# A change to a kernel

A Trainium2 kernel in raw Bass. Each change is traced through the code before it is run; then its result is given, and at the end why.

## The inputs

From the reference program:

~~~python
D_MODEL = 1024
BATCH = 1
SEQ = 1024
DEPTH = 1
DEC_BATCH = 1
DEC_SEQ = 512
PAST_LEN = 128
N_META = 16
GRID_W = 64
HEAD_DIM = 64
NA_HEADS = 8
NA_WIDTH = NA_HEADS * HEAD_DIM
NA_MAX_KH = 8
NA_KW = 16
DIFF_HEADS = 4
DIFF_WIDTH = DIFF_HEADS * 2 * HEAD_DIM
MIX_WIDTH = NA_WIDTH + DIFF_WIDTH
PROJ_WIDTH = 3 * NA_WIDTH + 3 * DIFF_WIDTH
Q_BLOCK = 128
ROPE_THETA = 10000.0
N_EXPERTS = 16
EC_CAPACITY_FACTOR = 2
D_FF_EXPERT = 2048
RMS_EPS = 1e-6
SUBLN_EPS = 1e-5
kernel_name = 'hymba_na_diffattn_ec_encoder'
_drawn_inputs = setup_inputs
def setup_inputs(seed: int = 0) -> dict:
    key = jax.random.key(seed)
    ks = jax.random.split(key, 20)
    f32 = jnp.float32
    nrm = lambda k, shape, s: jax.random.normal(k, shape, f32) * s
    return {
        'x_prompt': nrm(ks[0], (BATCH, SEQ, D_MODEL), 1.0),
        'x_sample': nrm(ks[1], (DEC_BATCH, DEC_SEQ, D_MODEL), 1.0),
        'meta_tokens': nrm(ks[2], (N_META, D_MODEL), 1.0),
        'norm_mix': 1.0 + nrm(ks[3], (DEPTH, D_MODEL), 0.01),
        'w_in': nrm(ks[4], (DEPTH, D_MODEL, PROJ_WIDTH), D_MODEL ** -0.5),
        'na_rpb': nrm(ks[5], (DEPTH, NA_HEADS, 2 * NA_MAX_KH - 1, 2 * NA_KW - 1), 0.02),
        'na_meta_bias': nrm(ks[6], (DEPTH, NA_HEADS, N_META), 0.02),
        'lambda_q1': nrm(ks[7], (DEPTH, HEAD_DIM), 0.1),
        'lambda_k1': nrm(ks[8], (DEPTH, HEAD_DIM), 0.1),
        'lambda_q2': nrm(ks[9], (DEPTH, HEAD_DIM), 0.1),
        'lambda_k2': nrm(ks[10], (DEPTH, HEAD_DIM), 0.1),
        'diff_subln': 1.0 + nrm(ks[11], (DEPTH, 2 * HEAD_DIM), 0.01),
        'w_out': nrm(ks[12], (DEPTH, MIX_WIDTH, D_MODEL), MIX_WIDTH ** -0.5),
        'norm_ffn': 1.0 + nrm(ks[13], (DEPTH, D_MODEL), 0.01),
        'w_router': nrm(ks[14], (DEPTH, D_MODEL, N_EXPERTS), D_MODEL ** -0.5),
        'w_gate': nrm(ks[15], (DEPTH, N_EXPERTS, D_MODEL, D_FF_EXPERT), D_MODEL ** -0.5),
        'w_up': nrm(ks[16], (DEPTH, N_EXPERTS, D_MODEL, D_FF_EXPERT), D_MODEL ** -0.5),
        'w_down': nrm(ks[17], (DEPTH, N_EXPERTS, D_FF_EXPERT, D_MODEL), D_FF_EXPERT ** -0.5),
        'final_norm': 1.0 + nrm(ks[18], (D_MODEL,), 0.01),
    }
def setup_inputs(seed=0):
    import zlib
    import numpy as np
    out = dict(_drawn_inputs(seed))
    spreads = {}
    factors = {'norm_mix': 4.65,
     'na_rpb': 8.0,
     'na_meta_bias': 8.0,
     'lambda_k1': 14.103,
     'lambda_q2': 5.126,
     'lambda_k2': 8.0,
     'diff_subln': 6.807,
     'norm_ffn': 4.663,
     'final_norm': 33.461,
     'lambda_q1': 4.076}
    for name, (base, spread) in spreads.items():
        noise = np.random.default_rng([zlib.crc32(name.encode()), seed]).standard_normal(out[name].shape)
        drawn = base * np.exp(spread * noise) if base else spread * noise
        out[name] = __import__('jax').numpy.asarray(drawn.astype(out[name].dtype))
    for name, factor in factors.items():
        out[name] = (out[name] * factor).astype(out[name].dtype)
    return out
~~~

## The kernel

This version passes the check below. Parts that the changes do not touch are left out, as marked.

~~~python
from contextlib import ExitStack
import numpy as np
import concourse.bass as bass
from concourse import mybir
f32 = mybir.dt.float32
f32r = mybir.dt.float32r
u32 = mybir.dt.uint32
ALU = mybir.AluOpType
ACT = mybir.ActivationFunctionType
AX = mybir.AxisListType
P = 128
D = 1024
KD = D // P
N_META = 16
GRID_W = 64
DH = 64
NA_HEADS = 8
N_PROMPT, N_SAMPLE = 1024, 512
N_REAL = N_PROMPT + N_SAMPLE
FULL = N_REAL // P
# ... lines 21 to 23 left out
PT = N_PROMPT // P
# ... lines 25 to 27 left out
N_EXP = 16
D_FF = 2048
CAP_P = 2 * (N_PROMPT + N_META) // N_EXP
CAP_S = 2 * (N_SAMPLE + N_META) // N_EXP
SLOTS = CAP_P + CAP_S
HS = SLOTS // 2
KH, KW = 8, 16
MASKED = -1e30
RMS_EPS, SUB_EPS = 1e-6, 1e-5
# ... lines 37 to 44 stand in the diff
        for t in range(FULL):
            first, tiles = (0, PT) if t < PT else (PT, FULL - PT)
            i = t - first
            k0 = min(max(i - 2, 0), tiles - 4)
            ninth = first + k0 + 4 if 2 <= i <= tiles - 3 else None
            out.append((a, t, P, first + k0, ninth, 2 * k0 - 2 * i + KH - 1))
# ... lines 51 to 57 left out
class Chain:
    def __init__(self, sem):
        self.sem, self.base, self.n, self.total = sem, 0, 0, 0
# ... lines 61 to 66 left out
    def mark(self, ins):
        ins.then_inc(self.sem, 1)
        self.n += 1
    def settle(self, eng):
        eng.wait_ge(self.sem, self.base + self.n)
# ... lines 72 to 74 left out
def build(nc, x_all, w_in, w_out, w_router, w_gate, w_up, w_down, rpb, meta_bias, lambdas, vecs,
# ... lines 76 to 79 left out
    COFF = 2 * KW - 1
    bias_h = nc.dram_tensor("column_bias", (GRID_W, NA_HEADS, ROFF, GRID_W), f32, kind="Internal")
    bias_d = bias_h.ap()
    ctx = ExitStack()
    with ctx:
# ... lines 85 to 87 left out
        def at(name, shape, off, dt=f32):
# ... lines 89 to 99 left out
        R = Region(start)
        ident = R("ident", [P, P])
        vec = R("vec", [P, 3 * KD])
        lam4 = R("lam4", [P, 4, DH])
        neglam = R("neglam", [P, 1])
# ... lines 105 to 113 left out
        ssum = R("ssum", [P, 4, 2])
        rec = R("rec", [P, 4, 2])
# ... lines 116 to 123 stand in the diff
        R = Region(const_end)
        hT = R("hT", [P, KD, NTOK])
        mix = R("mix", [P, NT, D])
# ... lines 127 to 136 left out
        R = Region(kind_off)
# ... lines 138 to 143 left out
        R = Region(kind_off)
# ... lines 145 to 148 left out
        e_df = R("e_df", [P, 2, 2, N_PROMPT + N_META])
# ... lines 150 to 152 left out
        R = Region(after_mix)
# ... lines 154 to 156 left out
        R = Region(const_end)
# ... lines 158 to 160 left out
        R = Region(kind_off)
# ... lines 162 to 168 left out
        R = Region(after_mix)
# ... lines 170 to 172 left out
        lg_e = R("lg_e", [P, 2, N_EXP])
        lg_a = R("lg_a", [P, 2, N_EXP])
        top_v = R("top_v", [48, 136])
        top_i = R("top_i", [48, 136], u32)
        top_f = R("top_f", [48, 136])
        top_m = R("top_m", [48, 136])
        slot_r = R("slot_r", [N_EXP, SLOTS])
# ... lines 180 to 197 stand in the diff
        yo = R("yo", [P, 2, D])
        junk3 = R("junk3", [P, 2, D])
        ps = ctx.enter_context(nc.psum_tensor("ps", [P, 8 * 512], f32))
        BANK = 512
        def sem(name):
            return ctx.enter_context(nc.semaphore(name))
# ... lines 204 to 218 left out
        df_s, df_m, df_e, df_c = sem("df_s"), sem("df_m"), sem("df_e"), sem("df_c")
# ... lines 220 to 227 left out
        ss2_ready, ms2_ready, rstd2_ready = sem("ss2_ready"), sem("ms2_ready"), sem("rstd2_ready")
        xn2_ready, h2_ready, h2_evac = sem("xn2_ready"), sem("h2_ready"), sem("h2_evac")
# ... lines 230 to 244 stand in the diff
        y_out = [sem(f"y_out{b}") for b in range(2)]
# ... lines 246 to 251 stand in the diff
        DF = diff_steps()
        NS, DS = len(NA), len(DF)
# ... lines 254 to 260 left out
        def _(sp):
            sp.dma_start(ident[:, :], ident_in).then_inc(const_in, 16)
            sp.dma_start(vec[:, :], vecs).then_inc(const_in, 16)
# ... lines 264 to 266 left out
            with sp.Fori(0, PAIRS) as i:
                for b in range(2):
                    sp.wait_ge(xn_ready, 2 * i)
                    sp.dma_start(xt[:, b, :], x_all[bass.ds((2 * i + b) * P, P), :]).then_inc(x_in[b], 16)
# ... lines 271 to 274 left out
            for n in range(flat // (P * 960)):
                dst = bass.AP(tensor=bias_h, offset=n * P * 960, ap=[[960, P], [1, 960]])
# ... lines 277 to 284 left out
            for c, n, ws in runs:
                first_off = ws - c + KW - 1
                src = bass.AP(tensor=rpb.tensor, offset=first_off, ap=[[COFF, hr], [1, KW]])
                dst = bass.AP(tensor=bias_h, offset=c * row + ws, ap=[[GRID_W, hr], [1, KW]])
                if n > 1:
                    src = bass.AP(tensor=rpb.tensor, offset=first_off, ap=[[0, n], [COFF, hr], [1, KW]])
                    dst = bass.AP(tensor=bias_h, offset=c * row + ws, ap=[[row + 1, n], [GRID_W, hr], [1, KW]])
# ... lines 292 to 313 left out
            with sp.Fori(0, UNITS) as u:
# ... lines 315 to 319 left out
                for src, dst in ((q_raw, q_swp), (k_raw, k_swp)):
                    for g in range(4):
                        o = g ^ 1
                        sp.dma_start(dst[32 * g:32 * g + 32, :], src[32 * o:32 * o + 32, :]).then_inc(swp_in, 16)
# ... lines 324 to 327 left out
            with sp.Fori(0, PAIRS) as i:
                for b in range(2):
                    sp.wait_ge(x2_ready, 2 * i)
                    sp.dma_start(xr[:, b, :], x_all[bass.ds((2 * i + b) * P, P), :]).then_inc(xr_in[b], 16)
                for b in range(2):
                    sp.wait_ge(x2_ready, 2 * i + b + 1)
                    sp.dma_start(acc_d[bass.ds((2 * i + b) * P, P), :], x2[:, b, :]).then_inc(x2_out[b], 16)
                for b in range(2):
                    sp.wait_ge(xn2_ready, 2 * i + b + 1)
                    sp.dma_start(h_d[bass.ds((2 * i + b) * P, P), :], xn2[:, b, :]).then_inc(xn2_out[b], 16)
            sp.dma_start(xr[0:TAIL, 0, :], x_all[N_REAL:NTOK, :]).then_inc(xr_in[0], 16)
            sp.wait_ge(x2_ready, FULL + 1)
            sp.dma_start(acc_d[N_REAL:NTOK, :], x2[0:TAIL, 0, :]).then_inc(x2_out[0], 16)
            sp.wait_ge(xn2_ready, FULL + 1)
# ... lines 342 to 358 stand in the diff
                             acc_d[2 * n * P:(2 * n + 2) * P, :].rearrange("(t p) d -> p t d", p=P)).then_inc(xf_in[n], 16)
            with sp.Fori(0, PAIRS) as i:
                for b in range(2):
                    sp.wait_ge(y3, 2 * i + b + 1)
                    sp.dma_start(y[bass.ds((2 * i + b) * P, P), :], yo[:, b, :]).then_inc(y_out[b], 16)
# ... lines 364 to 366 left out
        def _(act):
            own = Chain(act_own)
            def copy(out, in_, scale=1.0):
                return act.activation(out, in_, ACT.Copy, scale=scale)
# ... lines 371 to 382 left out
            def evac_qk(base, q_dst, k_dst):
                for n in range(8):
                    c, which = n // 2, n % 2
                    act.wait_ge(pj_ready, base + n + 1)
                    src = ps[:, (6 + n % 2) * BANK:(6 + n % 2) * BANK + QCH]
                    dst = (q_dst, k_dst)[which]
                    copy(dst[:, c * QCH:(c + 1) * QCH], src, DH ** -0.5 if which == 0 else 1.0).then_inc(qk_evac, 1)
            with act.Fori(0, UNITS) as u:
                evac_qk(u * 12, qT, kT)
                for s in range(NS + 2):
                    if s >= 2:
                        n = s - 2
                        a, t, rows, k0, ninth, _ = NA[n]
# ... lines 396 to 411 left out
            with act.Fori(0, UNITS) as u:
# ... lines 413 to 415 left out
                for s in range(DS + 3):
# ... lines 417 to 434 left out
                    if 0 <= s - 3 < DS:
                        n = s - 3
                        t, rows, keep, k0, kt = DF[n]
# ... lines 438 to 443 left out
            def c_pair(i, bs, rows):
# ... lines 445 to 447 left out
                for b in bs:
# ... lines 449 to 455 left out
                    copy(xn2[0:rows, b, :], x2[0:rows, b, :], rstd[0:rows, b, :]).then_inc(xn2_ready, 1)
                for b in bs:
                    act.wait_ge(lg_max, 2 * i + b + 1)
                    act.wait_ge(affT_ready, 2 * i)
                    act.activation(lg_e[0:rows, b, :], ps[0:rows, (4 + 2 * b) * BANK:(4 + 2 * b) * BANK + N_EXP], ACT.Exp,
                                   bias=nmax[0:rows, b, 0:1], accum_out=ssum[0:rows, b, 0:1]).then_inc(lg_exp, 1)
                for b in bs:
                    act.wait_ge(affT_ready, 2 * i + b + 1)
                    off = (4 + 2 * b) * BANK + 128
                    copy(aff_all[:, bass.ds((2 * i + b) * P, rows)], ps[0:N_EXP, off:off + rows]).then_inc(affT_evac, 1)
            def tile_of(i, b):
                return bass.ds(2 * i + b, 1)
# ... lines 468 to 521 stand in the diff
                    act.wait_ge(rstd3, 2 * n)
                    act.activation(junk3[:, b, :], xf[:, 2 * n + b, :], ACT.Square, accum_out=ms2[:, b, :]).then_inc(ss3, 1)
        @block.vector
        def _(dve):
# ... lines 526 to 538 left out
            def a_tiles(i, bs, rows):
# ... lines 540 to 547 left out
                for b in bs:
                    dve.wait_ge(xT_ready, 2 * i + b + 1)
                    src = ps[:, 2 * b * BANK:(2 * b + 2) * BANK].rearrange("p (k r) -> p k r", r=P)
# ... lines 551 to 619 left out
            with dve.Fori(0, UNITS) as u:
# ... lines 621 to 630 left out
                for t0, nt, rows in ((0, FULL, P), (FULL, 1, TAIL)):
                    src = ps[0:rows, 0:2 * BANK].rearrange("p (c n) -> p c n", c=2)
# ... lines 633 to 635 left out
                dve.sem_inc(df_msn, 1)
# ... lines 637 to 642 left out
                for s in range(DS + 4):
                    if 0 <= s - 2 < DS:
                        n = s - 2
                        t, rows, keep, k0, kt = DF[n]
# ... lines 647 to 649 left out
                        if kt > 4:
                            dve.tensor_copy(et_df[:, n % 2, 4 * P:8 * P].rearrange("p (j r) -> p j r", r=P)[:, :, 0:rows],
# ... lines 652 to 657 stand in the diff
                        if s >= 2:
                            dve.wait_ge(df_e, 2 * (u * DS + s - 1))
                        dve.tensor_copy(e_df[0:rows, s % 2, :, kt * P:w], nsm[0:rows, :, t * N_META:(t + 1) * N_META])
                        for c in range(2):
                            dve.wait_ge(df_s, 2 * (u * DS + s) + c + 1)
                            dve.tensor_scalar(e_df[0:rows, s % 2, c, 0:kt * P],
                                              ps[0:rows, 2 * c * BANK:2 * c * BANK + kt * P], -1.0,
                                              nmm[0:rows, c, t:t + 1], ALU.mult, ALU.min,
                                              accum_out=nmax[0:rows, s % 2, c:c + 1]).then_inc(df_m, 1)
                    if 0 <= s - 3 < DS:
                        n = s - 3
                        t, rows, keep, k0, kt = DF[n]
                        dve.wait_ge(df_o, u * DS + n + 1)
                        if n == DS - 1:
                            dve.wait_ge(df_sq, u * DS + n)
# ... lines 673 to 692 stand in the diff
            dve.tensor_scalar(ms_d[:, :, :], ms_d[:, :, :], 1.0 / (P * keep2), SUB_EPS / keep2, ALU.mult, ALU.add).then_inc(sub_ms, 1)
            own.mark(dve.memset(aff[:, :], -1.0))
            own.settle(dve)
            dve.wait_ge(sub_rstd, 1)
            own.flat()
            def c_pair(i, bs, rows):
                for b in bs:
                    dve.wait_ge(mT_ready, 2 * i)
                    t = bass.ds(2 * i + b, 1)
                    dve.tensor_tensor(mixs[0:rows, b, NA_W:D].rearrange("p (h f) -> p h f", f=P),
# ... lines 703 to 705 left out
                                      ALU.mult).then_inc(mixs_d, 1)
                for b in bs:
                    dve.wait_ge(mT_ready, 2 * i + b + 1)
                    src = ps[:, 2 * b * BANK:(2 * b + 2) * BANK].rearrange("p (k r) -> p k r", r=P)
# ... lines 710 to 722 left out
                for b in bs:
                    dve.wait_ge(h2_ready, 2 * i + b + 1)
                    dve.wait_ge(lg_ready, 2 * i)
                    src = ps[:, 2 * b * BANK:(2 * b + 2) * BANK].rearrange("p (k r) -> p k r", r=P)
# ... lines 727 to 750 left out
            for r in range(-(-CAP_P // 8)):
                top = top_v[:, 8 * r:8 * r + 8]
                own.mark(dve.max(top, aff[:, :]))
                own.settle(dve)
                own.mark(dve.max_index(top_i[:, 8 * r:8 * r + 8], top, aff[:, :]))
                own.mark(dve.match_replace(aff[:, :], top, aff[:, :], -1.0))
                own.settle(dve)
# ... lines 758 to 840 stand in the diff
                    dve.wait_ge(ss3, 2 * i + b + 1)
                    dve.tensor_scalar(ms2[:, b, :], ms2[:, b, :], 1.0 / D, RMS_EPS, ALU.mult, ALU.add).then_inc(ms3, 1)
                for b in range(2):
                    dve.wait_ge(rstd3, 2 * i + b + 1)
                    dve.wait_ge(y_out[b], 16 * i)
                    dve.scalar_tensor_tensor(out=yo[:, b, :], in0=xf[:, bass.ds(2 * i + b, 1), :].rearrange("p o d -> p (o d)"),
                                             scalar=rstd[:, b, :], in1=g_fin[:, :], op0=ALU.mult,
                                             op1=ALU.mult).then_inc(y3, 1)
        @block.tensor
        def _(pe):
# ... lines 851 to 1015 left out
            def c_pair(i, bs, rows):
# ... lines 1017 to 1046 left out
                for b in bs:
                    pe.wait_ge(lg_aff, 2 * i + b + 1)
                    off = (4 + 2 * b) * BANK + 128
                    pe.transpose(ps[0:N_EXP, off:off + rows], lg_a[0:rows, b, :], ident[0:rows, 0:rows]).then_inc(affT_ready, 1)
            with pe.Fori(0, PAIRS) as i:
# ... lines 1052 to 1054 left out
            for n, src in enumerate((slot_r, slot_g)):
                for hh in range(2):
# ... lines 1057 to 1139 stand in the diff
                return pool.tensor_tensor(out, in_, expo, ALU.pow)
            pool.wait_ge(consts_dve, 1)
            def stats(i, bs, rows, ready, src, done):
                for b in bs:
                    pool.wait_ge(ready, 2 * i + b + 1)
                    rsqrt(rstd[0:rows, b, :], src[0:rows, b, :], half_neg[0:rows, 0:1]).then_inc(done, 1)
# ... lines 1146 to 1151 left out
            with pool.Fori(0, PAIRS) as i:
# ... lines 1153 to 1155 left out
            for b in range(2):
                full = 16 * (PAIRS + (1 - b))
# ... lines 1158 to 1164 stand in the diff
                apart(pool)
                for hh in range(2):
# ... lines 1167 to 1187 stand in the diff
def kernel(**inputs):
    import concourse.bacc as bacc
# ... lines 1190 to 1192 left out
    meta_pos = np.arange(N_META)
# ... lines 1194 to 1223 left out
~~~

## The check

Each version is built for the chip and then run in the instruction-level simulator with its race detector on. The run must end, and the outputs must be finite and agree with the reference within bounds. A version can fail by a data race, a semaphore race, a deadlock, NaN or inf, wrong values, a read of memory that it has not written, or a refusal by the build. The simulator fills memory that was never written with NaN and refuses most reads of bytes that still belong to an earlier tile.

## Change 1, to the kernel above

~~~diff
--- before.py
+++ after.py
@@ -37,8 +37,12 @@
 LAMBDA_INIT = 0.2
 QCH = NTOK // 4
 FCH = 256
-NCH = D_FF // FCH
-FT = FCH // P
+NF = D_FF // P
+PIECE = KD * FCH
+GU = 2 * D_FF // FCH
+PIECES = GU + KD
+NRAW, NW = 4, 6
+LEAD = 4
 def na_steps():
     out = []
     for a in range(2):
@@ -116,8 +120,8 @@
         gate_cur = R("gate_cur", [HS, 2])
         e_sq = R("e_sq", [P, 2, P])
         sr = R("sr", [P, 2, 1])
-        idxT = R("idxT", [HS, 2, N_EXP + 1], u32)
-        gateT = R("gateT", [HS, 2, N_EXP + 1])
+        idxT = R("idxT", [HS, 2, N_EXP], u32)
+        gateT = R("gateT", [HS, 2, N_EXP])
         idx_gather = R("idx_gather", [HS, 2], u32)
         idx_scatter = R("idx_scatter", [HS, 2], u32)
         const_end = R.off
@@ -180,18 +184,19 @@
         slot_g = R("slot_g", [N_EXP, SLOTS])
         assert R.off <= kind_off - 2 * NT * UNITS * 4 - 64
         R = Region(const_end)
-        raw = R("raw", [P, 2, 3, 2048])
-        w_hi = R("w_hi", [P, 2, 3, 2048], f32r)
-        w_lo = R("w_lo", [P, 2, 3, 2048], f32r)
+        raw = R("raw", [P, NRAW, PIECE])
+        w_hi = R("w_hi", [P, NW, PIECE], f32r)
+        w_lo = R("w_lo", [P, NW, PIECE], f32r)
         xg = R("xg", [HS, 2, D])
-        xe_hi = R("xe_hi", [P, KD, SLOTS], f32r)
-        xe_lo = R("xe_lo", [P, KD, SLOTS], f32r)
+        xe = R("xe", [P, KD, 2, SLOTS], f32r)
+        hid = R("hid", [P, NF, 2, SLOTS], f32r)
+        part = R("part", [P, 2, 2, SLOTS])
+        gusum = R("gusum", [P, 2, 2, SLOTS])
+        sil = R("sil", [P, 2, SLOTS])
+        hf = R("hf", [P, 2, SLOTS])
+        y_part = R("y_part", [P, 2, SLOTS])
         yT = R("yT", [P, KD, SLOTS])
         ye = R("ye", [HS, 2, D])
-        sil = R("sil", [P, 2, SLOTS])
-        hf = R("hf", [P, 2, SLOTS])
-        a_hi = R("a_hi", [P, 2, FT, SLOTS], f32r)
-        a_lo = R("a_lo", [P, 2, FT, SLOTS], f32r)
         R = Region(const_end)
         g_fin = R("g_fin", [P, D])
         xf = R("xf", [P, FULL, D])
@@ -230,15 +235,15 @@
         lg_ready, lg_max, lg_exp, lg_aff = sem("lg_ready"), sem("lg_max"), sem("lg_exp"), sem("lg_aff")
         affT_ready, affT_evac = sem("affT_ready"), sem("affT_evac")
         slots_ready, slotT_ready, idx_ready = sem("slots_ready"), sem("slotT_ready"), sem("idx_ready")
-        raw_in = [[sem(f"raw_in{b}{j}") for j in range(3)] for b in range(2)]
-        hi_done, lo_done, dn_used = sem("hi_done"), sem("lo_done"), sem("dn_used")
+        raw_in = [sem(f"raw_in{b}") for b in range(NRAW)]
+        hi_done, lo_done = sem("hi_done"), sem("lo_done")
         idx_cp, gather_in = sem("idx_cp"), sem("gather_in")
         xgT_ready, xe_hi_done, xe_lo_done = sem("xgT_ready"), sem("xe_hi_done"), sem("xe_lo_done")
-        gu_ready, silu_done, act_f, act_hi, act_lo = (sem("gu_ready"), sem("silu_done"), sem("act_f"),
-                                                       sem("act_hi"), sem("act_lo"))
-        y_ready, yT_a, yT_d, yt_ready = sem("y_ready"), sem("yT_a"), sem("yT_d"), sem("yt_ready")
+        gu_ready, part_done, sum_done, silu_done = sem("gu_ready"), sem("part_done"), sem("sum_done"), sem("silu_done")
+        hf_done, hid_hi, hid_lo = sem("hf_done"), sem("hid_hi"), sem("hid_lo")
+        dn_ready, ypart_done, yT_done, yt_ready = sem("dn_ready"), sem("ypart_done"), sem("yT_done"), sem("yt_ready")
         ye_a, ye_d, gate_cp = sem("ye_a"), sem("ye_d"), sem("gate_cp")
-        idx_sc, scatter_out = sem("idx_sc"), sem("scatter_out")
+        idx_sc, scatter_out, added = sem("idx_sc"), sem("scatter_out"), sem("added")
         g_in = sem("g_in")
         xf_in = [sem(f"xf_in{n}") for n in range(FULL // 2)]
         ss3, ms3, rstd3, y3 = sem("ss3"), sem("ms3"), sem("rstd3"), sem("y3")
@@ -246,6 +251,13 @@
         block = ctx.enter_context(nc.Block())
         passed = {e.engine: sem(f"passed_{n}") for n, e in
                   (("act", nc.scalar), ("dve", nc.vector), ("pe", nc.tensor), ("pool", nc.gpsimd))}
+        def freed(eng, e, n):
+            if n < NW:
+                eng.wait_ge(dn_ready, KD * e + n + PIECES - NW - GU + 1)
+            elif n < GU + NW:
+                eng.wait_ge(gu_ready, NF * e + 2 * ((n - NW) // 2) + 2)
+            else:
+                eng.wait_ge(dn_ready, KD * e + n - NW - GU + 1 + KD)
         def apart(eng):
             eng.sem_inc(passed[eng.engine], 1)
         NA = na_steps()
@@ -342,17 +354,19 @@
             sp.dma_start(h_d[N_REAL:NTOK, :], xn2[0:TAIL, 0, :]).then_inc(xn2_out[0], 16)
             sp.wait_ge(lg_ready, NT)
             with sp.Fori(0, N_EXP) as e:
-                for c in range(NCH):
-                    b = c % 2
-                    sp.wait_ge(lo_done, 3 * NCH * e + 3 * (c + 1))
-                    for j, w in ((0, w_gate), (1, w_up)):
-                        sp.dma_start(raw[:, b, j, :].rearrange("p (k f) -> p k f", f=FCH),
-                                     w[bass.ds(e, 1), :, c * FCH:(c + 1) * FCH]
-                                     .rearrange("o (k p) f -> p (o k) f", p=P)).then_inc(raw_in[b][j], 16)
-                    sp.dma_start(raw[:, b, 2, :].rearrange("p (m n) -> p m n", n=D),
-                                 w_down[bass.ds(e, 1), c * FCH:(c + 1) * FCH, :]
-                                 .rearrange("o (m p) n -> p (o m) n", p=P)).then_inc(raw_in[b][2], 16)
-            sp.wait_ge(scatter_out, 32 * N_EXP)
+                one = bass.ds(e, 1)
+                for n in range(PIECES):
+                    sp.wait_ge(lo_done, PIECES * e + n + 1)
+                    if n < GU:
+                        c = n // 2
+                        src = (w_gate, w_up)[n % 2][one, :, c * FCH:(c + 1) * FCH].rearrange("o (k p) f -> p (o k) f", p=P)
+                        dst = raw[:, n % NRAW, :].rearrange("p (k f) -> p k f", f=FCH)
+                    else:
+                        c = n - GU
+                        src = w_down[one, :, c * P:(c + 1) * P].rearrange("o (m p) n -> p (o m) n", p=P)
+                        dst = raw[:, n % NRAW, :].rearrange("p (m n) -> p m n", n=P)
+                    sp.dma_start(dst, src).then_inc(raw_in[n % NRAW], 16)
+            sp.wait_ge(added, N_EXP + 1)
             sp.dma_start(g_fin[:, :], final_norm.partition_broadcast(P)).then_inc(g_in, 16)
             for n in range(PAIRS):
                 sp.dma_start(xf[:, 2 * n:2 * n + 2, :],
@@ -468,54 +482,60 @@
             with act.Fori(0, PAIRS) as i:
                 c_pair(i, (0, 1), P)
             c_pair(PAIRS, (0,), TAIL)
-            def split_hi(e, c, j):
-                f = e * NCH + c
-                b = c % 2
-                act.wait_ge(raw_in[b][j], 16 * (e * (NCH // 2) + c // 2) + 16)
-                if j == 2:
-                    act.wait_ge(dn_used, f + 1)
-                else:
-                    act.wait_ge(gu_ready, FT * f)
-                copy(w_hi[:, b, j, :], raw[:, b, j, :]).then_inc(hi_done, 1)
-            def silu(e, c):
-                f = e * NCH + c
-                for m in range(FT):
-                    n = FT * f + m
-                    act.wait_ge(gu_ready, n + 1 + FT)
-                    act.wait_ge(act_f, n)
-                    off = (4 + m) * BANK
-                    act.activation(sil[:, m, :], ps[:, off:off + SLOTS], ACT.Silu).then_inc(silu_done, 1)
-                for m in range(FT):
-                    n = FT * f + m
-                    act.wait_ge(act_f, n + 2)
-                    act.wait_ge(dn_used, f + 1)
-                    copy(a_hi[:, c % 2, m, :], hf[:, m, :]).then_inc(act_hi, 1)
+            def split_hi(e, n):
+                e, n = (e + 1, n - PIECES) if n >= PIECES else (e, n)
+                act.wait_ge(raw_in[n % NRAW], 16 * (e * (PIECES // NRAW) + n // NRAW) + 16)
+                freed(act, e, n)
+                copy(w_hi[:, n % NW, :], raw[:, n % NRAW, :]).then_inc(hi_done, 1)
+            def hidden_hi(e, m):
+                i = NF * e + m
+                act.wait_ge(hf_done, i + 1)
+                act.wait_ge(dn_ready, KD * e + KD)
+                copy(hid[:, m, 0, :], hf[:, m % 2, :]).then_inc(hid_hi, 1)
             def xe_hi_part(turn):
                 for k in range(KD):
                     act.wait_ge(xgT_ready, turn * (KD // 2) + k // 2 + 1)
-                    off = (6 + (k // 2) % 2) * BANK + (k % 2) * SLOTS
-                    copy(xe_hi[:, k, :], ps[:, off:off + SLOTS], vec[:, KD + k:KD + k + 1]).then_inc(xe_hi_done, 1)
-            act.sem_inc(act_hi, 1)
+                    off = (k // 2) * BANK + (k % 2) * SLOTS
+                    copy(xe[:, k, 0, :], ps[:, off:off + SLOTS], vec[:, KD + k:KD + k + 1]).then_inc(xe_hi_done, 1)
+            def result_rows(e, half):
+                act.wait_ge(yt_ready, 2 * e + half + 1)
+                act.wait_ge(added, e + 1)
+                act.wait_ge(gate_cp, e + 1)
+                copy(ye[:, 0, half * 512:(half + 1) * 512], ps[0:HS, 6 * BANK:7 * BANK],
+                     gate_cur[:, 0:1]).then_inc(ye_a, 1)
+            def expert(e, last):
+                for m in range(NF):
+                    i = NF * e + m
+                    split_hi(e, m + LEAD)
+                    act.wait_ge(gu_ready, i + 1)
+                    act.wait_ge(sum_done, i)
+                    src = ps[:, 2 * (m % 2) * BANK:2 * (m % 2 + 1) * BANK].rearrange("p (j n) -> p j n", j=2)
+                    copy(part[:, m % 2, :, :], src[:, :, SLOTS:2 * SLOTS]).then_inc(part_done, 1)
+                    if m > 0:
+                        hidden_hi(e, m - 1)
+                    act.wait_ge(sum_done, i + 2)
+                    act.activation(sil[:, m % 2, :], gusum[:, m % 2, 0, :], ACT.Silu).then_inc(silu_done, 1)
+                hidden_hi(e, NF - 1)
+                for d in range(KD):
+                    i = KD * e + d
+                    if not last or d < KD - LEAD:
+                        split_hi(e, GU + d + LEAD)
+                    if d == 4 and not last:
+                        xe_hi_part(e + 1)
+                    if d == 5:
+                        result_rows(e, 0)
+                    act.wait_ge(dn_ready, i + 1 + KD)
+                    act.wait_ge(yT_done, i)
+                    off = (4 + d % 2) * BANK + SLOTS
+                    copy(y_part[:, d % 2, :], ps[:, off:off + SLOTS]).then_inc(ypart_done, 1)
+                result_rows(e, 1)
+            act.sem_inc(ye_a, 1)
+            for n in range(LEAD):
+                split_hi(0, n)
             xe_hi_part(0)
-            with act.Fori(0, N_EXP) as e:
-                for c in range(NCH):
-                    split_hi(e, c, 0)
-                    split_hi(e, c, 1)
-                    if c >= 1:
-                        silu(e, c - 1)
-                    split_hi(e, c, 2)
-                silu(e, NCH - 1)
-                xe_hi_part(e + 1)
-                for q in (0, 2):
-                    act.wait_ge(y_ready, e * 3 + q + 1)
-                    act.wait_ge(yt_ready, 2 * e)
-                    copy(yT[:, 2 * q:2 * q + 2, :], ps[:, q * BANK:q * BANK + 2 * SLOTS]
-                         .rearrange("p (j n) -> p j n", n=SLOTS)).then_inc(yT_a, 1)
-                for hh in range(2):
-                    act.wait_ge(yt_ready, 2 * e + hh + 1)
-                    act.wait_ge(scatter_out, 32 * e)
-                    act.wait_ge(gate_cp, e + 1)
-                    copy(ye[:, hh, 0:512], ps[0:HS, 6 * BANK:7 * BANK], gate_cur[:, hh:hh + 1]).then_inc(ye_a, 1)
+            with act.Fori(0, N_EXP - 1) as e:
+                expert(e, False)
+            expert(N_EXP - 1, True)
             for n in range(PAIRS):
                 act.wait_ge(xf_in[n], 16)
                 for b in range(2):
@@ -652,6 +672,20 @@
                                             ps[:, 5 * BANK:6 * BANK].rearrange("p (j r) -> p j r", r=P)[:, :, 0:rows])
                         dve.tensor_copy(et_df[0:N_META, n % 2, 8 * P:8 * P + rows],
                                         ps[0:N_META, 6 * BANK:6 * BANK + rows]).then_inc(df_et_d, 1)
+                    if 0 <= s - 1 < DS:
+                        n = s - 1
+                        t, rows, keep, k0, kt = DF[n]
+                        w = kt * P + N_META
+                        b = n % 2
+                        dve.wait_ge(df_e, 2 * (u * DS + n) + 2)
+                        own.mark(dve.reciprocal(rec[0:rows, n % 4, :], ssum[0:rows, n % 4, :]))
+                        own.settle(dve)
+                        own.mark(dve.tensor_scalar(sr[0:rows, b, :], rec[0:rows, n % 4, 1:2], ssum[0:rows, n % 4, 0:1],
+                                                   neglam[0:rows, :], ALU.mult, ALU.mult))
+                        own.settle(dve)
+                        dve.scalar_tensor_tensor(out=e_df[0:rows, b, 0, 0:w], in0=e_df[0:rows, b, 1, 0:w],
+                                                 scalar=sr[0:rows, b, :], in1=e_df[0:rows, b, 0, 0:w],
+                                                 op0=ALU.mult, op1=ALU.add).then_inc(df_c, 1)
                     if s < DS:
                         t, rows, keep, k0, kt = DF[s]
                         w = kt * P + N_META
@@ -673,20 +707,6 @@
                         dve.tensor_scalar(mix[0:keep, t, bass.ds(NA_W + u * P, P)],
                                           ps[0:keep, 7 * BANK:7 * BANK + P],
                                           rec[0:keep, n % 4, 0:1], None, ALU.mult).then_inc(df_mix, 1)
-                    if 0 <= s - 1 < DS:
-                        n = s - 1
-                        t, rows, keep, k0, kt = DF[n]
-                        w = kt * P + N_META
-                        b = n % 2
-                        dve.wait_ge(df_e, 2 * (u * DS + n) + 2)
-                        own.mark(dve.reciprocal(rec[0:rows, n % 4, :], ssum[0:rows, n % 4, :]))
-                        own.settle(dve)
-                        own.mark(dve.tensor_scalar(sr[0:rows, b, :], rec[0:rows, n % 4, 1:2], ssum[0:rows, n % 4, 0:1],
-                                                   neglam[0:rows, :], ALU.mult, ALU.mult))
-                        own.settle(dve)
-                        dve.scalar_tensor_tensor(out=e_df[0:rows, b, 0, 0:w], in0=e_df[0:rows, b, 1, 0:w],
-                                                 scalar=sr[0:rows, b, :], in1=e_df[0:rows, b, 0, 0:w],
-                                                 op0=ALU.mult, op1=ALU.add).then_inc(df_c, 1)
                 own.leave(UNITS)
             dve.wait_ge(df_sq, DS * UNITS)
             keep2 = (1.0 - LAMBDA_INIT) ** 2
@@ -758,83 +778,87 @@
             own.mark(dve.tensor_copy(top_f[:, :], top_i[:, :]))
             own.settle(dve)
             for p0, first, meta0, cap, s0 in ((0, 0, N_REAL, CAP_P, 0), (32, N_PROMPT, N_REAL + N_META, CAP_S, CAP_P)):
-                part = slice(p0, p0 + N_EXP)
+                lanes = slice(p0, p0 + N_EXP)
                 shift = first - N_META
-                own.mark(dve.tensor_scalar(top_m[part, 0:cap], top_f[part, 0:cap], float(N_META),
+                own.mark(dve.tensor_scalar(top_m[lanes, 0:cap], top_f[lanes, 0:cap], float(N_META),
                                            float(meta0 - shift), ALU.is_lt, ALU.mult))
                 own.settle(dve)
-                own.mark(dve.scalar_tensor_tensor(out=slot_r[:, s0:s0 + cap], in0=top_f[part, 0:cap],
-                                                  scalar=float(shift), in1=top_m[part, 0:cap],
+                own.mark(dve.scalar_tensor_tensor(out=slot_r[:, s0:s0 + cap], in0=top_f[lanes, 0:cap],
+                                                  scalar=float(shift), in1=top_m[lanes, 0:cap],
                                                   op0=ALU.add, op1=ALU.add))
-                own.mark(dve.tensor_copy(slot_g[:, s0:s0 + cap], top_v[part, 0:cap]))
+                own.mark(dve.tensor_copy(slot_g[:, s0:s0 + cap], top_v[lanes, 0:cap]))
             own.settle(dve)
             dve.memset(mx0[:, 0, :], 0.0).then_inc(slots_ready, 1)
             dve.wait_ge(slotT_ready, 1)
             for hh in range(2):
                 own.mark(dve.tensor_copy(idxT[:, hh, 0:N_EXP], ps[0:HS, hh * P:hh * P + N_EXP]))
                 own.mark(dve.tensor_copy(gateT[:, hh, 0:N_EXP], ps[0:HS, (2 + hh) * P:(2 + hh) * P + N_EXP]))
-                own.mark(dve.tensor_copy(idxT[:, hh, N_EXP:N_EXP + 1], ps[0:HS, hh * P:hh * P + 1]))
             own.settle(dve)
             dve.memset(mx0[:, 0, :], 0.0).then_inc(idx_ready, 1)
             own.flat()
-            def split_lo(e, c, j):
-                f = e * NCH + c
-                b = c % 2
-                dve.wait_ge(hi_done, 3 * f + j + 1)
-                dve.tensor_tensor(w_lo[:, b, j, :], raw[:, b, j, :], w_hi[:, b, j, :].bitcast(f32),
+            def split_lo(e, n):
+                e, n = (e + 1, n - PIECES) if n >= PIECES else (e, n)
+                dve.wait_ge(hi_done, PIECES * e + n + 1)
+                dve.tensor_tensor(w_lo[:, n % NW, :], raw[:, n % NRAW, :], w_hi[:, n % NW, :].bitcast(f32),
                                   ALU.subtract).then_inc(lo_done, 1)
-            def hidden(e, c):
-                f = e * NCH + c
-                for m in range(FT):
-                    n = FT * f + m
-                    dve.wait_ge(silu_done, n + 1)
-                    dve.wait_ge(act_hi, n)
-                    dve.wait_ge(act_lo, n)
-                    off = (4 + m) * BANK + SLOTS
-                    dve.tensor_tensor(hf[:, m, :], sil[:, m, :], ps[:, off:off + SLOTS], ALU.mult).then_inc(act_f, 1)
-                for m in range(FT):
-                    n = FT * f + m
-                    dve.wait_ge(act_hi, n + 2)
-                    dve.tensor_tensor(a_lo[:, c % 2, m, :], hf[:, m, :], a_hi[:, c % 2, m, :].bitcast(f32),
-                                      ALU.subtract).then_inc(act_lo, 1)
+            def hidden_lo(e, m):
+                dve.wait_ge(hid_hi, NF * e + m + 1)
+                dve.tensor_tensor(hid[:, m, 1, :], hf[:, m % 2, :], hid[:, m, 0, :].bitcast(f32),
+                                  ALU.subtract).then_inc(hid_lo, 1)
             def xe_lo_part(turn):
                 for k in range(KD):
                     dve.wait_ge(xe_hi_done, turn * KD + 2 * (k // 2) + 2)
-                    off = (6 + (k // 2) % 2) * BANK + (k % 2) * SLOTS
-                    dve.scalar_tensor_tensor(out=xe_lo[:, k, :], in0=ps[:, off:off + SLOTS],
-                                             scalar=vec[:, KD + k:KD + k + 1], in1=xe_hi[:, k, :].bitcast(f32),
+                    off = (k // 2) * BANK + (k % 2) * SLOTS
+                    dve.scalar_tensor_tensor(out=xe[:, k, 1, :], in0=ps[:, off:off + SLOTS],
+                                             scalar=vec[:, KD + k:KD + k + 1], in1=xe[:, k, 0, :].bitcast(f32),
                                              op0=ALU.mult, op1=ALU.subtract).then_inc(xe_lo_done, 1)
-            dve.sem_inc(lo_done, 6)
-            dve.sem_inc(act_f, 1)
-            dve.sem_inc(act_lo, 1)
-            xe_lo_part(0)
-            with dve.Fori(0, N_EXP) as e:
-                dve.wait_ge(ye_a, 2 * e)
-                dve.wait_ge(ye_d, 2 * e)
+            def result_rows(e, half):
+                dve.wait_ge(yt_ready, 2 * e + half + 1)
+                dve.wait_ge(added, e + 1)
+                dve.wait_ge(gate_cp, e + 1)
+                dve.tensor_scalar(ye[:, 1, half * 512:(half + 1) * 512], ps[0:HS, 7 * BANK:8 * BANK],
+                                  gate_cur[:, 1:2], None, ALU.mult).then_inc(ye_d, 1)
+            def expert(e, last):
+                dve.wait_ge(ye_a, 2 * e + 1)
+                dve.wait_ge(ye_d, 2 * e + 1)
                 dve.tensor_copy(gate_cur[:, :].rearrange("p (h o) -> p h o", o=1),
                                 gateT[:, :, bass.ds(e, 1)]).then_inc(gate_cp, 1)
-                for c in range(NCH):
-                    split_lo(e, c, 0)
-                    split_lo(e, c, 1)
-                    if c >= 1:
-                        hidden(e, c - 1)
-                    split_lo(e, c, 2)
-                hidden(e, NCH - 1)
-                xe_lo_part(e + 1)
-                for q in (1, 3):
-                    if q < 3:
-                        dve.wait_ge(y_ready, e * 3 + q + 1)
-                    else:
-                        dve.wait_ge(dn_used, NCH * (e + 1) + 2)
-                    dve.wait_ge(yt_ready, 2 * e)
-                    dve.tensor_copy(yT[:, 2 * q:2 * q + 2, :], ps[:, q * BANK:q * BANK + 2 * SLOTS]
-                                    .rearrange("p (j n) -> p j n", n=SLOTS)).then_inc(yT_d, 1)
-                for hh in range(2):
-                    dve.wait_ge(yt_ready, 2 * e + hh + 1)
-                    dve.wait_ge(scatter_out, 32 * e)
-                    dve.wait_ge(gate_cp, e + 1)
-                    dve.tensor_scalar(ye[:, hh, 512:D], ps[0:HS, 7 * BANK:8 * BANK], gate_cur[:, hh:hh + 1], None,
-                                      ALU.mult).then_inc(ye_d, 1)
+                for m in range(NF):
+                    i = NF * e + m
+                    split_lo(e, m + LEAD)
+                    dve.wait_ge(part_done, i + 1)
+                    src = ps[:, 2 * (m % 2) * BANK:2 * (m % 2 + 1) * BANK].rearrange("p (j n) -> p j n", j=2)
+                    dve.tensor_tensor(gusum[:, m % 2, :, :], src[:, :, 0:SLOTS], part[:, m % 2, :, :],
+                                      ALU.add).then_inc(sum_done, 1)
+                    if m > 0:
+                        hidden_lo(e, m - 1)
+                    dve.wait_ge(silu_done, i + 1)
+                    dve.tensor_tensor(hf[:, m % 2, :], sil[:, m % 2, :], gusum[:, m % 2, 1, :],
+                                      ALU.mult).then_inc(hf_done, 1)
+                hidden_lo(e, NF - 1)
+                for d in range(KD):
+                    i = KD * e + d
+                    if not last or d < KD - LEAD:
+                        split_lo(e, GU + d + LEAD)
+                    if d == 4 and not last:
+                        xe_lo_part(e + 1)
+                    if d == 5:
+                        result_rows(e, 0)
+                    dve.wait_ge(ypart_done, i + 1)
+                    off = (4 + d % 2) * BANK
+                    dve.tensor_tensor(yT[:, d, :], ps[:, off:off + SLOTS], y_part[:, d % 2, :],
+                                      ALU.add).then_inc(yT_done, 1)
+                result_rows(e, 1)
+            dve.sem_inc(lo_done, NRAW)
+            dve.sem_inc(sum_done, 1)
+            dve.sem_inc(yT_done, 1)
+            dve.sem_inc(ye_d, 1)
+            for n in range(LEAD):
+                split_lo(0, n)
+            xe_lo_part(0)
+            with dve.Fori(0, N_EXP - 1) as e:
+                expert(e, False)
+            expert(N_EXP - 1, True)
             dve.wait_ge(g_in, 16)
             with dve.Fori(0, PAIRS) as i:
                 for b in range(2):
@@ -1057,83 +1081,65 @@
                     off = (2 * n + hh) * P
                     ins = pe.transpose(ps[0:HS, off:off + N_EXP], src[:, hh * HS:(hh + 1) * HS], ident[0:N_EXP, 0:N_EXP])
             ins.then_inc(slotT_ready, 1)
-            def gathered_to_columns(turn, prev):
+            def gathered_to_columns(turn):
                 pe.wait_ge(gather_in, 32 * (turn + 1))
-                if prev is not None:
-                    pe.wait_ge(ye_a, prev)
-                    pe.wait_ge(ye_d, prev)
-                for p in range(KD // 2):
-                    if p >= 2:
-                        pe.wait_ge(xe_lo_done, turn * KD + 2 * (p - 1))
-                    for k in (2 * p, 2 * p + 1):
-                        for hh in range(2):
-                            off = (6 + p % 2) * BANK + (k % 2) * SLOTS + hh * HS
-                            ins = pe.transpose(ps[:, off:off + HS], xg[:, hh, k * P:(k + 1) * P], ident[0:HS, 0:HS])
-                    ins.then_inc(xgT_ready, 1)
-            def up_gate(e, c):
-                f = e * NCH + c
-                b = c % 2
-                if c == 0:
-                    pe.wait_ge(xe_lo_done, KD * (e + 1))
-                for m in range(FT):
-                    pe.wait_ge(act_f, FT * f + m)
+                for k in range(KD):
+                    for hh in range(2):
+                        off = (k // 2) * BANK + (k % 2) * SLOTS + hh * HS
+                        ins = pe.transpose(ps[:, off:off + HS], xg[:, hh, k * P:(k + 1) * P], ident[0:HS, 0:HS])
+                    if k % 2:
+                        ins.then_inc(xgT_ready, 1)
+            def three(out, cols, slot, x, first, last):
+                pe.matmul(out, w_hi[:, slot, cols], x.rearrange("p h n -> p (h n)"), start=first, stop=False)
+                return pe.matmul(out[:, 0:SLOTS], w_lo[:, slot, cols], x[:, 0, :], start=False, stop=last)
+            def expert(e, last):
+                pe.wait_ge(xe_lo_done, KD * (e + 1))
+                for m in range(NF):
+                    i = NF * e + m
+                    pe.wait_ge(sum_done, i)
                     for j in range(2):
-                        if m == 0:
-                            pe.wait_ge(lo_done, 3 * f + j + 1 + 6)
-                        out = ps[:, (4 + m) * BANK + j * SLOTS:(4 + m) * BANK + (j + 1) * SLOTS]
+                        n = 2 * (m // 2) + j
+                        if m % 2 == 0:
+                            pe.wait_ge(lo_done, PIECES * e + n + 1 + NRAW)
+                        bank = 2 * (m % 2) + j
                         for k in range(KD):
-                            cols = slice(k * FCH + m * P, k * FCH + (m + 1) * P)
-                            pe.matmul(out, w_hi[:, b, j, cols], xe_hi[:, k, :], start=(k == 0), stop=False,
-                                      skip_group_check=True)
-                            pe.matmul(out, w_hi[:, b, j, cols], xe_lo[:, k, :], start=False, stop=False,
-                                      skip_group_check=True)
-                            ins = pe.matmul(out, w_lo[:, b, j, cols], xe_hi[:, k, :], start=False, stop=(k == KD - 1),
-                                            skip_group_check=True)
+                            c0 = k * FCH + (m % 2) * P
+                            ins = three(ps[:, bank * BANK:bank * BANK + 2 * SLOTS], slice(c0, c0 + P), n % NW,
+                                        xe[:, k, :, :], k == 0, k == KD - 1)
                     ins.then_inc(gu_ready, 1)
-            def down(e, c):
-                f = e * NCH + c
-                b = c % 2
-                pe.wait_ge(lo_done, 3 * f + 3 + 6)
-                pe.wait_ge(act_lo, FT * (f + 1) + 1)
-                for dt in range(KD):
-                    out = ps[:, (dt // 2) * BANK + (dt % 2) * SLOTS:(dt // 2) * BANK + (dt % 2 + 1) * SLOTS]
-                    for m in range(FT):
-                        cols = slice(m * D + dt * P, m * D + (dt + 1) * P)
-                        first = c == 0 and dt % 2 == 0 and m == 0
-                        last = c == NCH - 1 and m == FT - 1
-                        pe.matmul(out, w_hi[:, b, 2, cols], a_hi[:, b, m, :], start=first, stop=False,
-                                  skip_group_check=True)
-                        pe.matmul(out, w_hi[:, b, 2, cols], a_lo[:, b, m, :], start=False, stop=False,
-                                  skip_group_check=True)
-                        ins = pe.matmul(out, w_lo[:, b, 2, cols], a_hi[:, b, m, :], start=False, stop=last,
-                                        skip_group_check=True)
-                    if c == NCH - 1 and dt in (1, 3, 5):
-                        ins.then_inc(y_ready, 1)
-                ins.then_inc(dn_used, 1)
-            pe.sem_inc(gu_ready, FT)
-            pe.sem_inc(dn_used, 2)
-            gathered_to_columns(0, None)
-            with pe.Fori(0, N_EXP) as e:
-                for c in range(NCH):
-                    up_gate(e, c)
-                    if c >= 1:
-                        down(e, c - 1)
-                gathered_to_columns(e + 1, 2 * e)
-                down(e, NCH - 1)
+                for d in range(KD):
+                    i = KD * e + d
+                    n = GU + d
+                    pe.wait_ge(yT_done, i)
+                    pe.wait_ge(lo_done, PIECES * e + n + 1 + NRAW)
+                    bank = 4 + d % 2
+                    for m in range(NF):
+                        if d == 0 and m >= NF - 3:
+                            pe.wait_ge(hid_lo, NF * e + m + 1)
+                        ins = three(ps[:, bank * BANK:bank * BANK + 2 * SLOTS], slice(m * P, (m + 1) * P), n % NW,
+                                    hid[:, m, :, :], m == 0, m == NF - 1)
+                    ins.then_inc(dn_ready, 1)
+                    if d == 3 and not last:
+                        pe.wait_ge(sum_done, NF * (e + 1) + 1)
+                        gathered_to_columns(e + 1)
+                    if d > 0:
+                        result_columns(e, d - 1)
+                result_columns(e, KD - 1)
+            def result_columns(e, d):
+                pe.wait_ge(yT_done, KD * e + d + 2)
+                if d % 4 == 0:
+                    pe.wait_ge(ye_a, 2 * e + d // 4 + 1)
+                    pe.wait_ge(ye_d, 2 * e + d // 4 + 1)
                 for hh in range(2):
-                    if hh == 0:
-                        pe.wait_ge(xe_lo_done, KD * (e + 2))
-                    else:
-                        pe.wait_ge(ye_a, 2 * e + 1)
-                        pe.wait_ge(ye_d, 2 * e + 1)
-                    for k in range(KD):
-                        if hh == 0 and k % 4 == 0:
-                            pe.wait_ge(yT_a, 2 * e + k // 4 + 1)
-                        if hh == 0 and k % 4 == 2:
-                            pe.wait_ge(yT_d, 2 * e + k // 4 + 1)
-                        off = 6 * BANK + k * P
-                        ins = pe.transpose(ps[0:HS, off:off + P], yT[:, k, hh * HS:(hh + 1) * HS], ident[:, :])
+                    off = (6 + hh) * BANK + (d % 4) * P
+                    ins = pe.transpose(ps[0:HS, off:off + P], yT[:, d, hh * HS:(hh + 1) * HS], ident[:, :])
+                if d % 4 == 3:
                     ins.then_inc(yt_ready, 1)
+            pe.sem_inc(dn_ready, KD)
+            gathered_to_columns(0)
+            with pe.Fori(0, N_EXP - 1) as e:
+                expert(e, False)
+            expert(N_EXP - 1, True)
         @block.gpsimd
         def _(pool):
             def rsqrt(out, in_, expo):
@@ -1158,7 +1164,6 @@
                 pool.wait_ge(xn2_out[b], full)
                 pool.wait_ge(x2_out[b], full)
             def gather(turn):
-                pool.wait_ge(gather_in, 32 * turn)
                 pool.tensor_copy(idx_gather[:, :].rearrange("p (h o) -> p h o", o=1),
                                  idxT[:, :, bass.ds(turn, 1)]).then_inc(idx_cp, 1)
                 pool.wait_ge(idx_cp, turn + 1)
@@ -1167,21 +1172,25 @@
                     pool.indirect_dma_start(
                         out=xg[:, hh, :], out_offset=None, in_=h_d,
                         in_offset=bass.IndirectOffsetOnAxis(ap=idx_gather[:, hh:hh + 1], axis=0)).then_inc(gather_in, 16)
-            gather(0)
-            with pool.Fori(0, N_EXP) as e:
-                pool.wait_ge(xgT_ready, (KD // 2) * (e + 1))
-                gather(e + 1)
-                pool.wait_ge(scatter_out, 32 * e)
+            def scatter(e):
                 pool.tensor_copy(idx_scatter[:, :].rearrange("p (h o) -> p h o", o=1),
                                  idxT[:, :, bass.ds(e, 1)]).then_inc(idx_sc, 1)
                 pool.wait_ge(idx_sc, e + 1)
-                for hh in range(2):
-                    pool.wait_ge(ye_a, 2 * e + hh + 1)
-                    pool.wait_ge(ye_d, 2 * e + hh + 1)
+                for hh, done in ((0, ye_a), (1, ye_d)):
+                    pool.wait_ge(done, 2 * (e + 1) + 1)
                     apart(pool)
                     pool.indirect_dma_start(
                         out=acc_d, out_offset=bass.IndirectOffsetOnAxis(ap=idx_scatter[:, hh:hh + 1], axis=0),
                         in_=ye[:, hh, :], in_offset=None, compute_op=ALU.add).then_inc(scatter_out, 16)
+                pool.wait_ge(scatter_out, 32 * (e + 1))
+                pool.sem_inc(added, 1)
+            pool.sem_inc(added, 1)
+            gather(0)
+            with pool.Fori(0, N_EXP - 1) as e:
+                pool.wait_ge(xgT_ready, (KD // 2) * (e + 1))
+                gather(e + 1)
+                scatter(e)
+            scatter(N_EXP - 1)
             with pool.Fori(0, PAIRS) as i:
                 stats(i, (0, 1), P, ms3, ms2, rstd3)
 _OUT = "y_dram"
~~~

### Trace

1. Hunks in order.
 - Constants: NF=16, PIECE=2048, GU=16, PIECES=24, NRAW=4, NW=6, LEAD=4.
 - idxT/gateT lose one column.
 - Expert SBUF region: 4 `raw` slots, 6 `w_hi`/`w_lo` slots, joint `xe` and `hid`, new part/gusum/y_part.
 - Semaphores renamed or added; `freed` added.
 - SP loads 24 pieces per expert; `added` gates the final phase.
 - ACT and DVE expert loops rewritten.
 - DVE diff-attention block for s-1 moved ahead of the block for s.
 - PE: `three`, up in banks 0-3, down in banks 4-5, result transposes in banks 6-7.
 - Pool: gather loses a wait; scatter is split out.

2. Space. SLOTS=130+66=196. New expert region: raw 32768 + weights 98304 + xg 8192 + xe 12544 + hid 25088 + part 3136 + gusum 3136 + sil, hf, y_part 4704 + yT 6272 + ye 8192 = 202336 bytes. Usable is about 212992, leaving 10656 for constants. The printed constants come to about 3 KB; lines 105-113 are left out, so the total cannot be closed. Nothing printed exceeds it.

3. Moved diff block. At s it waits `df_e` for 2*(u*DS+s-1)+2, the exps of step s-1, whose `df_m` came one trip earlier. `rec` slots (s-1)%4 and (s-3)%4 differ, so the later read of `rec[n % 4]` is undisturbed. ACT lines 417-434 are left out; no printed line makes those exps depend on step s.

4. Raw slots. SP waits `lo_done >= 24e+n+1` with 4 granted, so piece n-4 is split, the previous user of slot n%4. ACT waits `raw_in` for 16*(6e+n//4)+16, and 24/4=6 DMAs per slot per expert match. One DMA is in flight per semaphore.

5. Weight slots, `freed`. n=0: the previous user is piece 18 of e-1, d=2; the count needed is 8+8(e-1)+3=8e+3, and the formula gives 8e+0+24-6-16+1=8e+3. n=5 at e=0 asks 8, which the initial grant meets. n=6 asks gu_ready 16e+2, both m=0 and m=1, the users of piece 0. n=22 asks 8e+1+8, down d=0 finished. All match.

6. Can ACT's lead deadlock? At m=4 it splits n=8, needing gu_ready 4, which it already waited for at m=3. At d=4 it splits piece 0 of e+1, needing d=2, already waited for at d=2. PE at m=4 needs pieces 4 and 5, split at ACT m=0 and m=1. No cycle.

7. `three`. The first matmul writes 392 columns of one bank (limit 512); the second adds w_lo*x_hi to columns 0-195. Summing both halves gives hi·hi+lo·hi+hi·lo. `xe[:, k]` and `hid[:, m]` are contiguous over (h n). The up columns k*256+(m%2)*128 and the down columns m*128 match the loads. The effect of dropping `skip_group_check` is not decided here.

8. PSUM up banks. PE at i waits `sum_done >= i` with one granted, so sum i-2 is done, the last reader of the pair 2*(m%2). ACT reads columns 196.. first; DVE reads only after `part_done`, so no two engines share the bank. `gathered_to_columns(e+1)` reuses banks 0-3 after sum_done 16(e+1)+1, all sums. The next expert waits xe_lo_done 8(e+1). Ordered.

9. Who orders `hid` before the down pass? DVE in trip m issues split_lo(m+4), sum(m), hidden_lo(m-1), then hf(m). ACT in trip m issues part(m), then hidden_hi(m-1). PE reads all of `hid[:, m, :, :]` at d=0 with `if d == 0 and m >= NF - 3: pe.wait_ge(hid_lo, NF * e + m + 1)`. NF-3 is 13, so m=0..12 have no wait of their own.

10. Do earlier PE waits cover m=0..12? The latest sum wait is at up m=15: sum_done >= 16e+15, minus the granted 1, which is 16e+14 sums, m=0..13. hidden_lo(11) was issued in DVE trip 12, before sum(13); the VectorE queue is strict FIFO by the Trainium skill's TensorE page, and hidden_lo(11) had itself waited `hid_hi` for 11. So m<=11 is covered.

11. m=12: hidden_lo(12) stands in trip 13 after sum(13), so its completion is not implied by sum(13). hidden_hi(12) follows part(13) on ACT and waits `hf_done` for 12; sum(13) implies only part(13). Can another wait close it? Down d=0 waits `lo_done >= 24e+16+1+4`, piece 16, split at DVE trip 12, before trip 13. `yT_done >= 8e` speaks of the previous expert. `ye_a`/`ye_d` come later. The hid_lo wait for m=13 stands after the m=12 matmuls are issued. For e=0 the numbers are sum_done 15, lo_done 21, hid_lo unwaited. Nothing orders the ACT and DVE writes of `hid[:, 12, 0]` and `hid[:, 12, 1]` before PE's read.

12. Does time hide it? Two up tiles and twelve down steps run between, so the values would probably be right; but elapsed time is no order, and the Trainium skill's big-picture page states that engines are parallel and meet only through semaphores. The WAR side is sound: hidden_hi waits dn_ready 8e+8.

13. part: ACT waits sum i-2. sil: sum(i) follows hf(i-1) on DVE. hf: hf(m) waits `silu_done` for m, ACT's silu(m) had waited for sum(m), and sum(m) follows hidden_lo(m-2) on DVE. y_part: ACT waits yT_done for d-2. Closed.

14. Results. `result_columns` waits both ye_a and ye_d at d%4==0, so banks 6 and 7 are evacuated; yt_ready comes after d%4==3. ACT's `result_rows(e, 0)` at d=5 needs PE result_columns 3, issued after down 4. No cycle.

15. Pool. The removed `gather_in` wait is replaced through `xgT_ready`, which PE posts after gather_in. idx_scatter is rewritten only after scatter_out 32(e+1). `added` reaches 17, the value SP awaits before writing g_fin and xf. The deepest gather is 15, so the dropped idxT column is unused.

16. Forecast: the counts mostly close, but the `hid_lo` guard starts one tile late, at m=13 where m=12 is needed. The missing order exists on every schedule from the first expert, so the race detector should report it first, with the simulator's group check and the unseen space total as lesser risks.

Verdict before the run: it fails with a data race (chance of passing: 12 in 100).

### Result

The version failed with a data race.

~~~text
RaceCondition: Single-core race (core 0)
READ(hid_122) without proper synchronization with prior op WRITE(hid_122) which is Activation instruction #633, but this READ is only synchronized with Activation instructions through #632.
Prior Instruction I-1658 : ACT Activation wait:S[dn_ready]>=R[Activation_tmp_1475] out=[dt.float32r@hid_122_set+4704:[[6272, 128], [1, 196]]] in=[dt.float32@hf_126_set:[[392, 128], [1, 196]], 0, 1, 0] func=ActivationFunctionType.Copy  update:S[hid_hi]++1
Current Instruction I-6619 :  PE Matmult out=[dt.float32@ps_set+2048:[[4096, 128], [1, 392]]] in=[dt.float32r@hid_122_set+4704:[[6272, 128], [1, 392]], dt.float32r@w_hi_118_set+9728:[[12288, 128], [1, 128]]] start_tensor_calc=False stop_tensor_calc=False tile_size=(128, 128) tile_position=(0, 0) 
~~~

## Trying a fix

Step 11 found this fault. In `hid_122_set+4704`, 4704 is 12 * 392, so ACT #633 is the `hid_hi` copy for m=12; the PE read at that offset is ordered only through #632. The first `hid_lo` wait must stand at m=12, so `NF - 3` becomes `NF - 4`.

~~~diff
--- before.py
+++ after.py
@@ -1115,5 +1115,5 @@
                     bank = 4 + d % 2
                     for m in range(NF):
-                        if d == 0 and m >= NF - 3:
+                        if d == 0 and m >= NF - 4:
                             pe.wait_ge(hid_lo, NF * e + m + 1)
                         ins = three(ps[:, bank * BANK:bank * BANK + 2 * SLOTS], slice(m * P, (m + 1) * P), n % NW,
~~~

At m=12 PE now waits `hid_lo` for NF * e + 13, which follows both the ACT and the DVE write of that tile. Tiles 0 to 11 stay behind the sum of m=13, and the detector let the first expert read them. The two producers need no later down step for m=12, so no cycle appears. The remaining risk is a hidden fault in result rows, scatter or the final phase; their printed counts close. Chance of passing: 86 in 100.

The patched version passed the check.

The run confirms that the shifted guard removes the reported race and that no second fault shows under this check; the patched version was not run on a chip. The patch cures the fault, since the `hid_lo` wait for m=12 follows both writes of that tile. It gives up only the overlap of the m=12 down matmuls with those writes, and keeps every other part of the change.

## Why change 1 failed

The deciding rule comes from the code and the Trainium skill's big-picture page: engines run in parallel and only semaphores order them. Before the change, `down` waited `act_lo` for FT * (f + 1) + 1, which with one granted covered every hidden tile that it read. A chip lacks the missing order too, so a late copy would feed stale `hid`; whether timing ever allows that is not run.

The trace in hindsight. Steps 9 to 11 decided it, reaching the very pair in the message. Step 12's "Two up tiles and twelve down steps run between" holds when counted from PE's up tile m=13, but not from sum(13): after sum(13), only up tile m=15 is sure to follow, because tile m=14 waits `sum_done` 16e+14, which proves sums 0..12 only. The twelve down steps, m=0..11, are right. Step 8 miscounts one wait: the expert that follows `gathered_to_columns(e + 1)` waits `xe_lo_done` 8(e+2), not 8(e+1); the order it concludes stands.

The runs settle the space doubt of step 2, since the build went through, and the `skip_group_check` doubt of step 7, since the patched version passed the check. Step 2 rested on left-out constants and step 3 on left-out ACT lines; the patched version changes only the guard, so neither hides a fault that this check finds.

To carry over. When a consumer loop skips waits for its early tiles because another semaphore is thought to cover them, count the last tile that semaphore proves finished on each producing engine, leaving out writes issued after the signalling instruction, and compare it with the first guarded tile.
